# A change to a kernel

A Trainium2 kernel in raw Bass. Each change is traced through the code before it is run; then its result is given, and at the end why.

## The inputs

From the reference program:

~~~python
D_MODEL = 1024
BATCH = 1
SEQ = 512
DEPTH = 2
CHUNK = 64
HEAD_DIM = 64
ROPE_THETA = 10000.0
RMS_EPS = 1e-6
A_Q_HEADS = 8
A_KV_HEADS = 2
A_WINDOW = 128
A_WINDOW_CHUNKS = A_WINDOW // CHUNK
B_HEADS = 4
B_LEFT_CHUNKS = 8
REL_CLIP = 128
C_HEADS = 4
C_BLOCK = 128
D_FF = 2816
CONV_WIDTH = 3
A_Q = A_Q_HEADS * HEAD_DIM
A_KV = A_KV_HEADS * HEAD_DIM
B_HD = B_HEADS * HEAD_DIM
C_HD = C_HEADS * HEAD_DIM
IN_SPLITS = [A_Q, A_KV, A_KV, B_HD, B_HD, B_HD, C_HD, C_HD, C_HD, C_HEADS]
N_IN = sum(IN_SPLITS)
N_BRANCH = 3
kernel_name = "hybrid_gated_swa_chunkrel_fox_convglu"
_drawn_inputs = setup_inputs
def setup_inputs(seed: int = 0) -> dict:
    key = jax.random.key(seed)
    ks = jax.random.split(key, 20)
    f32 = jnp.float32
    def nrm(k, shape, scale):
        return jax.random.normal(k, shape, f32) * scale
    L = DEPTH
    return {
        "x": nrm(ks[0], (BATCH, SEQ, D_MODEL), 1.0),
        "norm1_g": 1.0 + nrm(ks[1], (L, D_MODEL), 0.02),
        "w_in": nrm(ks[2], (L, D_MODEL, N_IN), D_MODEL ** -0.5),
        "b_f": 3.0 + nrm(ks[3], (L, C_HEADS), 0.5),
        "sinks": nrm(ks[4], (L, A_Q_HEADS), 0.5),
        "rel_bias": nrm(ks[5], (L, B_HEADS, 2 * REL_CLIP + 1), 0.1),
        "w_gate": nrm(ks[6], (L, D_MODEL, N_BRANCH * D_MODEL), D_MODEL ** -0.5),
        "b_gate": nrm(ks[7], (L, N_BRANCH * D_MODEL), 0.02),
        "w_br_a": nrm(ks[8], (L, A_Q, D_MODEL), A_Q ** -0.5),
        "w_br_b": nrm(ks[9], (L, B_HD, D_MODEL), B_HD ** -0.5),
        "w_br_c": nrm(ks[10], (L, C_HD, D_MODEL), C_HD ** -0.5),
        "w_out": nrm(ks[11], (L, D_MODEL, D_MODEL), D_MODEL ** -0.5),
        "norm2_g": 1.0 + nrm(ks[12], (L, D_MODEL), 0.02),
        "w_up": nrm(ks[13], (L, D_MODEL, 2 * D_FF), D_MODEL ** -0.5),
        "conv_w": nrm(ks[14], (L, CONV_WIDTH, 2 * D_FF), CONV_WIDTH ** -0.5),
        "conv_b": nrm(ks[15], (L, 2 * D_FF), 0.02),
        "w_down": nrm(ks[16], (L, D_FF, D_MODEL), D_FF ** -0.5),
        "final_g": 1.0 + nrm(ks[17], (D_MODEL,), 0.02),
    }
def setup_inputs(seed=0):
    import zlib
    import numpy as np
    out = dict(_drawn_inputs(seed))
    spreads = {}
    factors = {'norm1_g': 5.404,
     'sinks': 8.0,
     'rel_bias': 6.722,
     'b_gate': 8.0,
     'norm2_g': 2.786,
     'final_g': 2.873}
    for name, (base, spread) in spreads.items():
        noise = np.random.default_rng([zlib.crc32(name.encode()), seed]).standard_normal(out[name].shape)
        drawn = base * np.exp(spread * noise) if base else spread * noise
        out[name] = __import__('jax').numpy.asarray(drawn.astype(out[name].dtype))
    for name, factor in factors.items():
        out[name] = (out[name] * factor).astype(out[name].dtype)
    return out
~~~

## The kernel

This version passes the check below. Parts that the changes do not touch are left out, as marked.

~~~python
from contextlib import ExitStack
import concourse.bass as bass
import numpy as np
from concourse import mybir
F32 = mybir.dt.float32
F32R = mybir.dt.float32r
ACT = mybir.ActivationFunctionType
ALU = mybir.AluOpType
P = 128
L = 2
S = 512
D = 1024
C = D // P
T = S // P
HD = 64
Q_SCALE = HD ** -0.5
# ... lines 17 to 19 left out
REL_CLIP = 128
D_FF = 2816
# ... lines 22 to 27 stand in the diff
LOWEST = -3e38
WARM = 19
RAW = 4
SPL = 2
SLOT = 8 * P
# ... lines 33 to 43 left out
Q_WIN = {0: 0, 1: 1, 2: 2, 3: 3, 6: 4, 7: 5, 10: 6, 11: 7}
# ... lines 45 to 58 left out
STEPS = A_STEPS + [(p, t, s) for p in range(A_PAIRS, PAIRS) for t in range(T) for s in range(2)]
NSTEP = len(STEPS)
# ... lines 61 to 69 left out
def steps_per_unit():
# ... lines 71 to 73 left out
    first = [0] + done[:-1]
# ... lines 75 to 94 left out
NBANK = 4
assert GMIX % NBANK == 0 and NMIX % SPL == 0 and NUP % RAW == 0 and NDOWN % RAW == 0
# ... lines 97 to 106 stand in the diff
    before = min(q, KP) * len(SPLITS_1) + max(0, q - KP) * len(SPLITS_2)
    return before + splits_of(q).index(what) + 1
def order_of(q):
    return SECOND_PASS if q >= KP else FIRST_ENDS if q == KP - 1 else FIRST_PASS
# ... lines 111 to 118 stand in the diff
TILE_AT = {x: i + 1 for i, x in enumerate(TILE_ENDS)}
LAST_ORDER = (2, 3, 0, 1)
def const_array():
    i, j = np.arange(P)[:, None], np.arange(2 * P)[None, :]
# ... lines 123 to 136 left out
    return np.concatenate([parts[n] for n in CONST_AT], 1).astype(np.float32)
# ... lines 138 to 158 left out
TURNED = max(turned_at(i) + width(i) for i in range(NSTEP))
# ... lines 160 to 166 left out
    def __init__(self, sem, per_layer, head=0):
        self.sem, self.per_layer, self.head = sem, per_layer, head
    def at(self, layer, n):
        return layer * self.per_layer + (n + 1 + self.head)
def build(nc, A):
    with ExitStack() as ctx:
        def sb(name, shape, dt=F32):
            return ctx.enter_context(nc.sbuf_tensor(name, shape, dt))
        def under(name, shape, dt):
            with nc.sbuf_tensor(name, shape, dt) as t:
                return t
        def ps(name):
            return ctx.enter_context(nc.psum_tensor(name, [P, S], F32))
        def sem(name):
# ... lines 181 to 186 stand in the diff
        act2_f = under("act2_f", [P, HALVES[0] * 2 * S], F32)
        act2 = sb("act2", [P, HALVES[0], 2, S], F32R)
# ... lines 189 to 191 left out
        raw = sb("raw", [P, RAW, SLOT])
        whi = sb("whi", [P, SPL, SLOT], F32R)
# ... lines 194 to 199 stand in the diff
        prob = [sb(f"prob{i}", [P, S]) for i in range(NPROB)]
        probT_r = under("probT_r", [P, 2 * TURNED], F32R)
        probT = sb("probT", [P, 2, TURNED])
        v_odd = sb("v_odd", [P, CHUNKS // 2 - 1, P])
        tmp = [sb(f"tmp{i}", [P, S]) for i in range(2)]
# ... lines 205 to 211 left out
        first = sb("first", [P, SLOT // 2 + 2 * L * C])
# ... lines 213 to 243 left out
        def pair(x):
            return x.rearrange("p (i n) -> p i n", i=2)
# ... lines 246 to 256 left out
        pads = q[:, :, :].rearrange("p c s -> p (c s)")[:, 0:4 * HP].rearrange("p (i s) -> p i s", i=4)
        hpad = [[pads[:, 2 * i + j, :] for j in range(2)] for i in range(2)]
# ... lines 259 to 265 stand in the diff
                 [hg_flat[:, 0:4 * S], hg_flat[:, 4 * S:8 * S]]]
# ... lines 267 to 275 stand in the diff
        bank_s = [ps("scores0"), ps("scores1")]
        bank_t = ps("turned")
        bank_y = ps("branch")
# ... lines 279 to 285 stand in the diff
        half_in = sem("half_in")
        second_in = sem("second_in")
# ... lines 288 to 306 left out
        ssum_done = signal("ssum_done", 2 * C, C)
# ... lines 308 to 335 left out
        scores = signal("scores", NSTEP, 1)
# ... lines 337 to 356 left out
        hp = signal("hp", 2 * FF)
        pad0 = signal("pad0", 1)
# ... lines 359 to 365 stand in the diff
        glu_lo = signal("glu_lo", FF, 2)
        f_blank = sem("f_blank")
# ... lines 368 to 373 stand in the diff
        last_h = sem("last_h")
        last_l = sem("last_l")
        last_p = sem("last_p")
        tile_a = sem("tile_a")
        copied = sem("copied")
        fold = sem("fold")
# ... lines 380 to 388 left out
        fin_rec = sem("fin_rec")
        gain_row_in = sem("gain_row_in")
# ... lines 391 to 398 stand in the diff
        def gain(row, m):
            return gains[:, dsl(row * C + m, 1)]
        def cpar(l, chunk, what):
            return conv[:, dsl(l * (2 * FF * 4) + chunk * 4 + what, 1)]
# ... lines 403 to 424 left out
        def last_to(q_, what, part):
            ops = (x_ops if what[0] == "x" else w_ops)[q_ % 2][part]
            n = H2 if what[0] == "x" else S
            return {"01": ops[:, 0:2 * n], "23": ops[:, 2 * n:4 * n], "2": ops[:, 2 * n:3 * n], "3": ops[:, 3 * n:4 * n]}[what[1:]]
        def last_from(q_, what):
            if what[0] == "w":
                at = {"w01": 0, "w23": 2 * S, "w2": 2 * S}[what]
# ... lines 432 to 438 stand in the diff
        PAIR0 = (0, HALVES[0])
        def down_order(half):
# ... lines 441 to 447 left out
        def _(sp):
            sp.dma_start(first[:, :], A["first"]).then_inc(half_in, 16)
            def load_x(c):
                sp.dma_start(h[:, c, :], A["x"][:, c, :]).then_inc(x_in_s[c], 16)
            load_x(1)
            load_x(3)
            sp.dma_start(raw[:, 0, SLOT // 2:SLOT], A["w_in"][0, 0, :, SLOT // 2:SLOT]).then_inc(raw_in[0], 16)
# ... lines 455 to 480 left out
                wait_alone(sp, "sp", w_lo.sem, w_lo.at(l, NMIX + f - back))
# ... lines 482 to 493 left out
            def load_layer_head(l):
# ... lines 495 to 499 left out
                sp.dma_start(small[:, :], A["small"][l]).then_inc(small_in, 16)
            def place_forget(l):
                sp.wait_ge(f_lo.sem, f_lo.at(l, 0))
                sp.wait_ge(f_blank, 1)
                for i in range(2):
                    for f in range(4):
                        row = F_ROW[f] + i
                        sp.dma_start(fq[row:row + 1, f, :].bitcast(F32), f_part[i][f:f + 1, :].bitcast(F32)).then_inc(f_rows, 16)
                    for s in range(2):
                        row = F_ROW[s] + 2 + i
                        sp.dma_start(fk[row:row + 33:32, :].bitcast(F32), f_part[i][s:s + 3:2, :].bitcast(F32)).then_inc(f_rows, 16)
            def load_rel(l):
                sp.wait_ge(s_neg.sem, s_neg.at(l, -1))
                sp.dma_start(rel[:, :, :], A["rel"][l]).then_inc(relrow_in, 16)
            def load_down_last(l):
                for q_ in range(2 * KP):
                    if q_ < 2:
                        sp.wait_ge(w_lo.sem, w_lo.at(l, NMIX + NUP - 3 + 2 * q_))
                    elif q_ == 2:
# ... lines 519 to 526 stand in the diff
                for n in range(NMIX):
                    if (l, n) == (0, 1):
                        load_second()
                    elif n > 0:
                        load_mixer(l, n)
                    if l == 0 and n == 2:
                        sp.dma_start(consts[:, :], A["consts"]).then_inc(const_in, 16)
                    if n == 2 - l:
                        load_layer_head(l)
                    if n == 5:
# ... lines 537 to 542 stand in the diff
                    with sp.Fori(1, KP if l == L - 1 else HALVES[half] // 2) as it:
                        for jj in range(2):
                            load_up_pair(l, half, it * 2 + jj, jj)
# ... lines 546 to 551 left out
            for i, t in enumerate(LAST_ORDER):
                for half in range(1 if i == T - 1 else 0, 2):
                    sp.wait_ge(o_fin_v if half else o_fin_a, i + 1)
                    sp.dma_start(A["out"][0, t * P:(t + 1) * P, half * S:(half + 1) * S],
                                 out_st[:, t, half * S:(half + 1) * S]).then_inc(stored, 16)
            sp.wait_ge(stored, 2 * T * 16)
        @block.tensor
        def _(pe):
            mm = nc.tensor.matmul
# ... lines 561 to 767 left out
            def up_pair(l, half, j, jj, first):
                f = UP0[half] + 2 * j
                for i in range(2):
                    pe.wait_ge(w_lo.sem, w_lo.at(l, NMIX + f + i))
                    lead = first and half == 0
                    if not isinstance(j, int) or j >= 2:
                        before = (hp, 2 * (PAIR0[half] + j) + i - NBANK)
                    else:
                        before = (h_mid if half else h_new, C - NBANK + 2 * j + i)
                    up_unit(l, i, before, 2 * jj + i, first=lead and i == 0)
# ... lines 778 to 801 left out
            def tile(q_, x, t, start, stop, to=None, cols=slice(0, S)):
                at = LAST_W[x]
                a, b = [w_ops[q_ % 2][i][:, at + cols.start:at + cols.stop] for i in range(2)]
# ... lines 805 to 813 stand in the diff
                        pe.wait_ge(last_l, split_at(q_, NEEDS[x]))
                        if q_ == 0 and x == "p1":
                            pe.wait_ge(fin_res, 2 * T)
                        if q_ == 0 and x in ("p6", "p4"):
# ... lines 818 to 827 stand in the diff
                ends = (2 * KP - 2, 2 * KP - 1)
                for x in SECOND_PASS[0:2]:
                    for t in range(2):
                        for q_ in ends:
                            pe.wait_ge(last_l, split_at(q_, NEEDS[x]))
                            last = tile(q_, x, t, False, q_ == ends[1])
                        last.then_inc(tile_b, 1)
                for q_ in ends:
                    last = tile(q_, "p3", 0, False, q_ == ends[1])
                last.then_inc(tile_b, 1)
                tile(ends[0], "p3", 1, False, False)
                tile(ends[1], "p3", 1, False, True, cols=slice(0, 2 * P)).then_inc(tile_b, 1)
                pe.wait_ge(fold, FOLD_AT[("p4", 1)])
                tile(ends[1], "p3", 1, True, True, to=bank[2][:, 0:2 * P], cols=slice(2 * P, S)).then_inc(tile_b, 1)
# ... lines 842 to 865 left out
        def _(act):
# ... lines 867 to 908 left out
            def first_square(c):
                if c >= 2:
                    act.wait_ge(ssum_done.sem, c - 1)
                to = ssum if c == 0 else sq[c % 2]
# ... lines 913 to 934 left out
            def split_qk_hi(l, item):
                kind, c, s, to = item
# ... lines 937 to 993 left out
            def rotate(l, n):
# ... lines 995 to 998 left out
                scale = Q_SCALE if n in Q_WIN else 1.0
                for r in range(4):
                    src, sign = (r + 1, -scale) if r % 2 == 0 else (r - 1, scale)
# ... lines 1002 to 1006 left out
            def after(l, n):
# ... lines 1008 to 1010 left out
                if u[0] == "gate":
# ... lines 1012 to 1016 left out
                    fn(t[:, :], t[:, :], ACT.Tanh, scale=0.5, bias=gate_b[:, e:e + 1]).then_inc(gate_t.sem, 1)
# ... lines 1018 to 1023 left out
            def conv_tap2(l, i, jj, pair):
                act.wait_ge(hp.sem, hp.at(l, 2 * pair + i))
                if l == L - 1:
                    act.wait_ge(glu.sem, glu.at(l, pair - 2))
                else:
# ... lines 1029 to 1040 stand in the diff
                    gated(l, half, j - 1, 1 - jj)
            def gated(l, half, j, jj):
# ... lines 1043 to 1049 stand in the diff
                fn(act2[:, dsl(j, 1), 0, :].rearrange("p c s -> p (c s)"), th[jj], ACT.Copy).then_inc(glu_hi.sem, 1)
            def residual_in(dh):
                for t in range(T):
                    act.wait_ge(fin_tr, dh * T + t + 1)
                    fn(y_sum[dh][t], bank_r[t][:, :], ACT.Copy).then_inc(fin_res, 1)
            def last_hi(l, q_, what):
                first = q_ < KP
                s, r = q_ % 2, raw_last[q_ % 3]
                if q_ >= 2:
                    x = {"w01": "p5", "x01": "p6", "x2": "p5", "w23": "p4", "x3": "p4"}[what] if q_ < KP else order_of(q_ - 2)[-1]
                    act.wait_ge(last_p, product_at(q_ - 2, x))
                elif what[0] == "w":
                    act.wait_ge(used.sem, used.at(l, NMIX + NUP - (2 if (q_, what) == (0, "w01") else 1)))
# ... lines 1063 to 1084 stand in the diff
                        for t in range(2):
                            if t == 0:
                                act.wait_ge(tile_a, 1)
# ... lines 1088 to 1093 stand in the diff
                        split_hi_ffn(l, 0, 0, SLOT)
                    elif (l, n) == (0, 0):
                        act.wait_ge(second_in, 16)
                        fn(whi[:, 1, 0:SLOT // 2], raw[:, 1, 0:SLOT // 2], ACT.Copy).then_inc(second_hi, 1)
                        act.wait_ge(raw_in[1], 16)
                        fn(whi[:, 1, SLOT // 2:SLOT], raw[:, 1, SLOT // 2:SLOT], ACT.Copy).then_inc(w_hi.sem, 1)
# ... lines 1100 to 1126 left out
                    if n == QK_UNIT:
                        for item in SPLIT_QK[0]:
# ... lines 1129 to 1134 stand in the diff
                for half in range(1 if l == L - 1 else 2):
                    last = FF - 1 if l == L - 1 else HALVES[half] - 1
# ... lines 1137 to 1139 left out
                    up_pair(l, half, 0, 0, False)
                    if half == 0:
                        root(l, 1)
# ... lines 1143 to 1157 stand in the diff
                        f = DOWN0[half] + u
                        split_hi_ffn(l, f, f % RAW, cols)
                        if u == 0:
                            conv_tap2(l, 0, 1, PAIR0[half] + last)
# ... lines 1162 to 1171 left out
            def square_left(i, t):
                if i > 0:
                    act.wait_ge(fin_left, i)
                act.wait_ge(fold, FOLD_AT[("p7l", t - 2) if t > 1 else ("p2", t)])
# ... lines 1176 to 1219 left out
        def _(dve):
# ... lines 1221 to 1268 left out
            def forget_x(l):
                dve.wait_ge(f_ps.sem, f_ps.at(l, 0))
                for t in range(T):
                    r, c = slice(32 * t, 32 * t + 4), slice(t * P, (t + 1) * P)
                    last = ve.tensor_tensor(f_lin[0:4, c], bank_t[r, 0:P], rt[r, c], ALU.mult)
# ... lines 1274 to 1303 left out
            def split_qk_lo(l, n, item):
                kind, c, s, to = item
# ... lines 1306 to 1416 left out
            def after(l, n):
# ... lines 1418 to 1427 left out
                elif u[0] == "win":
                    i = u[1]
                    if i in ROPE:
                        scale = Q_SCALE if i in Q_WIN else 1.0
# ... lines 1432 to 1450 left out
                elif u[0] == "proj":
# ... lines 1452 to 1469 left out
                    if u[1] == 2:
                        for m in (2 * u[2], 2 * u[2] + 1):
                            dve.wait_ge(m_hi.sem, m_hi.at(l, m))
                            ve.scalar_tensor_tensor(out=act2[:, MERGED_AT[m], 1, :], in0=acc[m], scalar=0.5,
                                                    in1=act2[:, MERGED_AT[m], 0, :].bitcast(F32),
                                                    op0=ALU.mult, op1=ALU.subtract).then_inc(m_lo.sem, 1)
                else:
                    m = u[1]
                    ve.tensor_tensor(h[:, m, :], h[:, m, :], b[:, :], ALU.add).then_inc(h_new.sem, 1)
# ... lines 1479 to 1481 left out
            def hp_evac(l, half, i, j, jj):
                dve.wait_ge(used.sem, used.at(l, NMIX + UP0[half] + 2 * j + i))
                ve.tensor_tensor(hpad[i][jj][:, 2:HP], bank[2 * jj + i][:, :], rt[:, :], ALU.mult).then_inc(hp.sem, 1)
            def taps(l, half, i, j, jj):
                pair = PAIR0[half] + j
                e = 2 * pair + i
                dve.wait_ge(tap2.sem, tap2.at(l, e))
                ve.scalar_tensor_tensor(out=cv[i][jj], in0=hpad[i][jj][:, 1:HP - 1], scalar=cpar(l, i * FF + pair, 1),
                                        in1=cv[i][jj], op0=ALU.mult, op1=ALU.add).then_inc(tap1.sem, 1)
                dve.wait_ge(tap1.sem, tap1.at(l, e))
                ve.scalar_tensor_tensor(out=cv[i][jj], in0=hpad[i][jj][:, 0:S], scalar=cpar(l, i * FF + pair, 0),
                                        in1=cv[i][jj], op0=ALU.mult, op1=ALU.add).then_inc(tap0.sem, 1)
# ... lines 1494 to 1507 stand in the diff
                to = act2[:, dsl(j, 1), :, :].rearrange("p c i s -> p (c i) s")
                ve.tensor_tensor(to[:, 1, :], th[jj], to[:, 0, :].bitcast(F32), ALU.subtract).then_inc(glu_lo.sem, 1)
            def down_evac(l, half, u, m):
# ... lines 1511 to 1513 left out
                ve.tensor_tensor(h[:, m, :], h[:, m, :], bank[m % NBANK][:, :],
                                 ALU.add).then_inc(h_new.sem if half else h_mid.sem, 1)
            def up_pair(l, half, j, jj, before, before2):
                f = UP0[half] + 2 * j
                if not (half == 0 and isinstance(j, int) and j == 0):
                    split_lo_ffn(l, f, 2 * jj, SLOT)
                if before2 and l < L - 1:
                    gated_lo(l, half, j - 2, jj)
                elif before and not before2 and half == 0:
                    dve.wait_ge(pad0.sem, pad0.at(l, 0))
                    dve.wait_ge(rt_done.sem, rt_done.at(l, 1))
                    hp_evac(l, half, 0, 0, 0)
                if before:
                    taps(l, half, 0, j - 1, 1 - jj)
                    hp_evac(l, half, 1, j - 1, 1 - jj)
                elif half == 1:
                    down_evac(l, 0, 2 * C - 1, C - 1)
                if not before and half == 0:
                    sum_lo(l, 1)
                else:
                    split_lo_ffn(l, f + 1, 2 * jj + 1, SLOT)
                if before:
                    gated(l, half, j - 1, 1 - jj)
                if before or half == 1:
                    hp_evac(l, half, 0, j, jj)
                else:
                    reciprocal_rms(l, 1)
                    ve.memset(pads[:, :, 0:2], 0.0).then_inc(pad0.sem, 1)
            def last_lo(q_, what):
# ... lines 1543 to 1568 stand in the diff
                    ve.tensor_tensor(y_sum[dh][i], y_sum[dh][i], what,
                                     ALU.subtract if x == "p4" else ALU.add).then_inc(fold, 1)
            def down_last(l, last):
                late = list(LATE_FOLDS)
                for q_ in range(2 * KP):
# ... lines 1574 to 1583 stand in the diff
                    if q_ > KP:
                        for x, t in late[0:2]:
                            fold_in(x, t)
                        late = late[2:]
            def halve_gate_bias(l):
                dve.wait_ge(small_in, 16 * l + 16)
                ve.tensor_scalar(gate_b[:, :], small[:, 0:3 * C], 0.5, None, ALU.mult).then_inc(half_b.sem, 1)
            for l in range(L):
                for n in range(NMIX):
                    if n + 1 == NMIX:
                        split_lo_ffn(l, 0, 0, SLOT)
                    elif (l, n) == (0, 0):
                        dve.wait_ge(second_hi, 1)
                        ve.tensor_tensor(wlo[:, 1, 0:SLOT // 2], raw[:, 1, 0:SLOT // 2],
                                         whi[:, 1, 0:SLOT // 2].bitcast(F32), ALU.subtract).then_inc(second_lo, 1)
                        dve.wait_ge(w_hi.sem, w_hi.at(0, 1))
                        ve.tensor_tensor(wlo[:, 1, SLOT // 2:SLOT], raw[:, 1, SLOT // 2:SLOT],
                                         whi[:, 1, SLOT // 2:SLOT].bitcast(F32), ALU.subtract).then_inc(w_lo.sem, 1)
# ... lines 1602 to 1654 left out
                    if n not in ROPE:
# ... lines 1656 to 1672 stand in the diff
                        split_lo_ffn(l, f, f % RAW, HALVES[half] // 2 * P)
                        if u == 0:
                            gated_lo(l, half, last - 1, 0)
                            taps(l, half, 0, last, 1)
# ... lines 1677 to 1718 left out
        def _(pool):
            def add_square(m, ready, own):
                if m == 0:
                    wait_alone(pool, "pool", sq_done.sem, ready)
                    nc.gpsimd.tensor_copy(ssum[:, :], sq[0][:, :]).then_inc(ssum_done.sem, 1)
                else:
                    pool.wait_ge(sq_done.sem, ready)
                    pool.wait_ge(ssum_done.sem, own)
                    nc.gpsimd.tensor_tensor(ssum[:, :], ssum[:, :], sq[m % 2][:, :], ALU.add).then_inc(ssum_done.sem, 1)
# ... lines 1728 to 1731 left out
            for l in range(L):
                for e in range(2):
                    if (l, e) == (L - 1, 1):
# ... lines 1735 to 1772 stand in the diff
                nc.gpsimd.tensor_tensor(y_gained[t], y_sum[0][t], gain_row[:, 0:S], ALU.mult).then_inc(fin_yg, 1)
def kernel(**inputs):
# ... lines 1775 to 1799 left out
    down = tiles(a["w_down"], P).reshape(L, C, P, FF, P)
    halves = [down[:, :, :, 0:HALVES[0]], down[:, :, :, HALVES[0]:]]
# ... lines 1802 to 1808 stand in the diff
        "w_br_a": tiles(a["w_br_a"][:, heads], 2 * P), "w_br_b": tiles(a["w_br_b"], 2 * P),
        "w_br_c": tiles(a["w_br_c"], 2 * P), "w_out": tiles(a["w_out"], P), "w_up": tiles(a["w_up"], P),
        "w_down0": downs[0], "w_down1": downs[1], "w_last1": last1, "w_last2": last2,
        "first": np.concatenate([tiles(w_in, P)[0, 0, :, 0:SLOT // 2], chunks(norms).reshape(P, -1)], 1),
# ... lines 1813 to 1818 left out
    aps = {}
# ... lines 1820 to 1825 stand in the diff
    return r.results[0]["out_0"]
~~~

## The check

Each version is built for the chip and then run in the instruction-level simulator with its race detector on. The run must end, and the outputs must be finite and agree with the reference within bounds. A version can fail by a data race, a semaphore race, a deadlock, NaN or inf, wrong values, a read of memory that it has not written, or a refusal by the build. The simulator fills memory that was never written with NaN and refuses most reads of bytes that still belong to an earlier tile.

## Change 1, to the kernel above

~~~diff
--- before.py
+++ after.py
@@ -22,6 +22,7 @@
 FF = D_FF // P
 HALVES = (12, 10)
 KP = FF // 2
+STAGE_UNIT = 55
 FIRST_PASS, SECOND_PASS = ("p1", "p5", "p6", "p4"), ("p7", "p2", "p3")
 FIRST_ENDS = ("p1", "p6", "p5", "p4")
 NEG = -1e30
@@ -97,10 +98,10 @@
 Q_A11, Q_S2, Q_A12, Q_A22 = range(4)
 H2 = S // 2
 LAST_W = {"p1": 0, "p5": S, "p6": 2 * S, "p4": 3 * S, "p2": 0, "p3": S, "p7": 2 * S}
-LAST_X = {"p1": 0, "p6": H2, "p5": 2 * H2, "p4": 3 * H2, "p3": 0, "p7": H2, "p2": 2 * H2}
+LAST_X = {"p1": 0, "p6": H2, "p5": 2 * H2, "p4": 3 * H2, "p2": 0, "p7": H2, "p3": 2 * H2}
 SPLITS_1 = ("w01", "x01", "x2", "w23", "x3")
 SPLITS_2 = ("w2", "x01", "w01", "x2")
-NEEDS = {"p1": "x01", "p5": "x2", "p6": "w23", "p4": "x3", "p7": "x01", "p2": "x2", "p3": "x2"}
+NEEDS = {"p1": "x01", "p5": "x2", "p6": "w23", "p4": "x3", "p7": "x01", "p2": "w01", "p3": "x2"}
 def splits_of(q):
     return SPLITS_1 if q < KP else SPLITS_2
 def split_at(q, what):
@@ -111,8 +112,8 @@
 def product_at(q, x):
     before = min(q, KP) * len(FIRST_PASS) + max(0, q - KP) * len(SECOND_PASS)
     return before + order_of(q).index(x) + 1
-FOLDS = [("u", 0), ("u", 1), ("v", 0), ("v", 1)]
-LATE_FOLDS = [("w", 0), ("w", 1), ("u21", 0), ("u21", 1), ("v12", 0), ("v12", 1), ("v22", 0), ("v22", 1), ("p4", 0), ("p4", 1)]
+FOLDS = [("u", 0), ("u", 1)]
+LATE_FOLDS = [(x, t) for x in ("p4", "w21", "w22", "p5", "u12") for t in range(2)]
 END_FOLDS = [("p7l", 0), ("p7r", 0), ("p7l", 1), ("p7r", 1), ("p2", 0), ("p2", 1), ("p3", 0), ("p3", 1), ("p3h", 1)]
 FOLD_AT = {x: i + 1 for i, x in enumerate(FOLDS + LATE_FOLDS + END_FOLDS)}
 TILE_ENDS = [("p7", 0), ("p7", 1), ("p2", 0), ("p2", 1), ("p3", 0), ("p3", 1), ("p3h", 1)]
@@ -181,6 +182,7 @@
             return ctx.enter_context(nc.semaphore(name))
         def signal(name, per_layer, head=0):
             return Signal(sem(name), per_layer, head)
+        dsl = bass.ds
         h = sb("h", [P, C, S])
         hg_f = under("hg_f", [P, 2 * C * S], F32)
         hg = sb("hg", [P, 2, C, S], F32R)
@@ -194,6 +196,7 @@
         wlo = sb("wlo", [P, SPL, SLOT], F32R)
         rt = sb("rt", [P, S])
         tab = sb("tab", [P, 2, S])
+        s1_f = under("s1_f", [P, 5 * S], F32)
         fq = sb("fq", [P, 4, S], F32R)
         fk = sb("fk", [P, S], F32R)
         rel = sb("rel", [P, 4, S])
@@ -259,7 +262,8 @@
         cv = [[k[:, 2 * i + j, :] for j in range(2)] for i in range(2)]
         th = [v[:, j].rearrange("p t d -> p (t d)") for j in range(2)]
         x_raw = act2_f[:, 0:FF * S].rearrange("p (c s) -> p c s", s=S)
-        q_flat = q[:, :, :].rearrange("p c s -> p (c s)")
+        x_four = act2_f[:, 0:FF * S].rearrange("p (k i n) -> p k i n", i=4, n=H2)
+        s1_all = s1_f[:, :].rearrange("p (k n) -> p k n", n=H2)
         hg_flat = hg[:, :, :, :].rearrange("p i c s -> p (i c s)")
         raw_flat = raw[:, :, :].rearrange("p r n -> p (r n)")
         w_ops = [[whi[:, :, :].rearrange("p s n -> p (s n)"), wlo[:, :, :].rearrange("p s n -> p (s n)")],
@@ -267,9 +271,12 @@
         x_ops = [[probT_r[:, 0:2 * S], probT_r[:, 2 * S:4 * S]], [hg_flat[:, 8 * S:10 * S], hg_flat[:, 10 * S:12 * S]]]
         raw_last = [raw_flat[:, 0:4 * S], raw_flat[:, 4 * S:8 * S], hg_f[:, 12 * S:16 * S]]
         def x_quarter(p, i, n=1):
-            return act2_f[:, (4 * p + i) * H2:(4 * p + i + n) * H2]
+            return x_four[:, dsl(p, 1), i:i + n, :].rearrange("p k i n -> p (k i n)")
         def s1_of(p):
-            return act2_f[:, FF * S + p * H2:FF * S + (p + 1) * H2] if p < 4 else q_flat[:, 8 * S - (KP - p) * H2:8 * S - (KP - p - 1) * H2]
+            if isinstance(p, int) and p == KP - 1:
+                return act2_f[:, FF * S:FF * S + H2]
+            return s1_all[:, dsl(p, 1), :].rearrange("p k n -> p (k n)")
+        staged = [s1_f[:, :], probT[:, :, :].rearrange("p i n -> p (i n)")]
         w_sum, v_sum = [k[:, t, :] for t in range(2)], [k[:, 2 + t, :] for t in range(2)]
         u_sum = [v[:, t].rearrange("p t d -> p (t d)") for t in range(2)]
         bank = [ps(f"dense{i}") for i in range(NBANK)]
@@ -279,7 +286,7 @@
         bank_r = [bank_s[0], bank_s[1], bank_t, bank_y]
         junk_r = tmp[1][:, :]
         bank_of = {"p1": bank_s, "p5": [bank_t, bank_y], "p6": bank[0:2], "p4": bank[2:4],
-                   "p7": bank_s, "p2": [bank_t, bank_y], "p3": bank[0:2]}
+                   "p2": bank_s, "p3": [bank_t, bank_y], "p7": bank[0:2]}
         raw_in = [sem(f"raw_in{i}") for i in range(RAW)]
         warm = sem("warm")
         late_in = sem("late_in")
@@ -359,7 +366,6 @@
         tap2 = signal("tap2", 2 * FF)
         tap1 = signal("tap1", 2 * FF)
         tap0 = signal("tap0", 2 * FF)
-        tanh = signal("tanh", FF)
         silu = signal("silu", FF)
         glu = signal("glu", FF)
         glu_hi = signal("glu_hi", FF)
@@ -368,6 +374,8 @@
         f_rows = sem("f_rows")
         wf_zero = sem("wf_zero")
         last_in = [sem(f"last_in{i}") for i in range(3)]
+        staged_in = sem("staged_in")
+        staged_out = sem("staged_out")
         pair_sum = sem("pair_sum")
         w_sums = sem("w_sums")
         x_sums = sem("x_sums")
@@ -391,8 +399,7 @@
         o_fin_v = sem("o_fin_v")
         o_fin_a = sem("o_fin_a")
         stored = sem("stored")
-        dsl = bass.ds
-        past_wait = {e: sem(f"past_wait_{e}") for e in ("sp", "dve", "pool")}
+        past_wait = {e: sem(f"past_wait_{e}") for e in ("sp", "dve", "pool", "act")}
         def wait_alone(eng, name, sem_, value):
             eng.wait_ge(sem_, value)
             eng.sem_inc(past_wait[name], 1)
@@ -432,7 +439,7 @@
                 return raw_last[q_ % 3][:, at:at + (S if what == "w2" else 2 * S)]
             if q_ < KP:
                 return {"x01": x_quarter(q_, Q_A11, 2), "x2": s1_of(q_), "x3": x_quarter(q_, Q_A22)}[what]
-            return tmp[q_ % 2][:, :] if what == "x01" else x_quarter(q_ - KP, Q_A12)
+            return x_quarter(q_ - KP, *(Q_A12, 2) if what == "x01" else (Q_A11,))
         block = ctx.enter_context(nc.Block())
         UP0 = (0, 2 * HALVES[0] + 2 * C)
         DOWN0 = (2 * HALVES[0], 2 * FF + 2 * C)
@@ -519,8 +526,15 @@
                         sp.wait_ge(used.sem, used.at(l, NMIX + NUP - 1))
                     else:
                         sp.wait_ge(last_l, split_at(q_ - 3, "w23" if q_ - 3 < KP else "w01"))
-                    src = A["w_last1"][q_] if q_ < KP else A["w_last2"][q_ - KP]
-                    sp.dma_start(raw_last[q_ % 3][:, 0:4 * S if q_ < KP else 3 * S], src).then_inc(last_in[q_ % 3], 16)
+                    to = raw_last[q_ % 3]
+                    p = q_ % KP
+                    if q_ < KP:
+                        sp.dma_start(to[:, 0:S], A["w_last1"][p, :, 0:S]).then_inc(last_in[q_ % 3], 16)
+                        sp.wait_ge(staged_out, 16 * p + 16)
+                        sp.dma_start(to[:, S:4 * S], A["w_sums"][p, :, 0:3 * S]).then_inc(last_in[q_ % 3], 16)
+                    else:
+                        sp.dma_start(to[:, 2 * S:3 * S], A["w_sums"][p, :, 3 * S:4 * S]).then_inc(last_in[q_ % 3], 16)
+                        sp.dma_start(to[:, 0:2 * S], A["w_last2"][p]).then_inc(last_in[q_ % 3], 16)
                     if q_ == KP:
                         sp.dma_start(gain_row, A["gain_row"]).then_inc(gain_row_in, 16)
             for l in range(L):
@@ -537,6 +551,9 @@
                         load_rel(l)
                     if n == 19:
                         place_forget(l)
+                    if (l, n) == (L - 1, STAGE_UNIT - 4):
+                        sp.wait_ge(scores.sem, scores.at(l, NSTEP - 1))
+                        sp.dma_start(staged[0][:, 0:4 * S], A["w_last1"][0]).then_inc(staged_in, 16)
                 for half in range(1 if l == L - 1 else 2):
                     for j in range(2):
                         load_up_pair(l, half, j, j)
@@ -805,9 +822,9 @@
                 at = LAST_X[x] + t * P
                 x_hi, x_lo = [x_ops[q_ % 2][i][:, at:at + P] for i in range(2)]
                 to = bank_of[x][t][:, cols] if to is None else to
-                mm(to, x_hi, a, start=start, stop=False)
-                mm(to, x_hi, b, start=False, stop=False)
-                return mm(to, x_lo, a, start=False, stop=stop)
+                mm(to, x_hi, a, start=start, stop=False, skip_group_check=True)
+                mm(to, x_hi, b, start=False, stop=False, skip_group_check=True)
+                return mm(to, x_lo, a, start=False, stop=stop, skip_group_check=True)
             def down_last(l):
                 for q_ in range(2 * KP - 2):
                     for x in order_of(q_):
@@ -818,10 +835,10 @@
                             pe.wait_ge(hp.sem, hp.at(l, NUP - 3 if x == "p6" else NUP - 1))
                         for t in range(2):
                             if q_ == KP and x == "p7":
-                                pe.wait_ge(copied, t + 1)
+                                pe.wait_ge(fold, FOLD_AT[("u", t)])
                             elif q_ == KP:
-                                pe.wait_ge(fold, FOLD_AT[("v" if x == "p2" else "u", t)])
-                            last = tile(q_, x, t, q_ in (0, KP), q_ == KP - 1)
+                                pe.wait_ge(copied, 1 + t + (2 if x == "p3" else 0))
+                            last = tile(q_, x, t, q_ == 0, q_ == KP - 1)
                             if q_ == KP - 1 and t == 0:
                                 last.then_inc(tile_a, 1)
                         last.then_inc(last_p, 1)
@@ -1029,12 +1046,14 @@
                     act.wait_ge(glu_lo.sem, glu_lo.at(l, pair - 2))
                 fn(cv[i][jj], hpad[i][jj][:, 2:HP], ACT.Identity, scale=cpar(l, i * FF + pair, 2),
                    bias=cpar(l, i * FF + pair, 3)).then_inc(tap2.sem, 1)
-            def up_pair(l, half, j, jj, before):
+            def up_pair(l, half, j, jj, before, store=None):
                 f, pair = UP0[half] + 2 * j, PAIR0[half] + j
                 if not (half == 0 and isinstance(j, int) and j == 0):
                     split_hi_ffn(l, f, 2 * jj, SLOT)
                 if before:
                     conv_tap2(l, 0, 1 - jj, pair - 1)
+                if store is not None:
+                    store_staged(store, staged[1])
                 if before or half == 1:
                     split_hi_ffn(l, f + 1, 2 * jj + 1, SLOT)
                 if before:
@@ -1043,7 +1062,7 @@
                 pair = PAIR0[half] + j
                 conv_tap2(l, 1, jj, pair)
                 act.wait_ge(tap0.sem, tap0.at(l, 2 * pair))
-                fn(th[jj], cv[0][jj], ACT.Tanh, scale=0.5).then_inc(tanh.sem, 1)
+                fn(th[jj], cv[0][jj], ACT.Silu).then_inc(silu.sem, 1)
                 if l == L - 1:
                     return
                 act.wait_ge(glu.sem, glu.at(l, pair))
@@ -1063,22 +1082,30 @@
                 elif q_ == 1:
                     act.wait_ge(used.sem, used.at(l, NMIX + NUP - 1))
                 if what[0] == "w":
-                    act.wait_ge(last_in[q_ % 3], 16 * (q_ // 3 + 1))
-                    act.wait_ge(w_sums, 3 * q_ + (1 if what == "w01" else 3) if first else 3 * KP + q_ - KP + 1)
+                    act.wait_ge(last_in[q_ % 3], 32 * (q_ // 3 + 1))
                 elif first and what != "x3":
                     act.wait_ge(pair_sum, 2 * q_ + 2)
                 elif first:
                     act.wait_ge(glu.sem, glu.at(l, 2 * q_ + 1))
                 elif what == "x01":
                     act.wait_ge(x_sums, q_ - KP + 1)
+                if (q_, what) == (0, "x01"):
+                    act.wait_ge(staged_out, 16 * KP)
                 fn(last_to(q_, what, 0), last_from(q_, what), ACT.Copy).then_inc(last_h, 1)
+            def load_staged(p):
+                wait_alone(act, "act", staged_out, 16 * p)
+                act.dma_start(staged[1][:, 0:4 * S], A["w_last1"][dsl(p, 1)].rearrange("u p n -> p (u n)")).then_inc(staged_in, 16)
+            def store_staged(p, to):
+                wait_alone(act, "act", w_sums, 4 * p + 4)
+                act.dma_start(A["w_sums"][dsl(p, 1)].rearrange("u p n -> p (u n)"), to[:, S:5 * S]).then_inc(staged_out, 16)
             def down_last(l, last):
-                conv_tap2(l, 0, 1, last)
                 for q_ in range(2 * KP):
                     for what in splits_of(q_):
                         last_hi(l, q_, what)
-                        if (q_, what) == (0, "w23"):
-                            gated(l, 0, last, 1)
+                    if q_ == 1:
+                        conv_tap2(l, 0, 1, last)
+                    if q_ == 2:
+                        gated(l, 0, last, 1)
                     if q_ == 2:
                         fn(stat[:, 1, 0:1], eps, ACT.Sqrt)
                     if q_ == KP:
@@ -1088,6 +1115,12 @@
                             else:
                                 act.wait_ge(last_p, product_at(KP - 1, "p1"))
                             fn(w_sum[t], bank_s[t][:, :], ACT.Copy).then_inc(copied, 1)
+                        for t in range(2):
+                            if t == 0:
+                                act.wait_ge(tile_a, 1 + FIRST_ENDS.index("p5"))
+                            else:
+                                act.wait_ge(last_p, product_at(KP - 1, "p5"))
+                            fn(v_sum[t], bank_of["p5"][t][:, :], ACT.Copy).then_inc(copied, 1)
             for l in range(L):
                 for n in range(NMIX):
                     if n + 1 == NMIX:
@@ -1129,6 +1162,8 @@
                             split_qk_hi(l, item)
                     for i in range(N_STEPS[n]):
                         attention_step(l, STEP0[n] + i)
+                    if (l, n) == (L - 1, STAGE_UNIT + 2):
+                        store_staged(0, staged[0])
                 split_hi_ffn(l, 1, 1, SLOT)
                 after(l, NMIX - 1)
                 act.wait_ge(late_in, 16)
@@ -1143,15 +1178,20 @@
                     up_pair(l, half, 1, 1, True)
                     if l == L - 1:
                         residual_in(0)
+                        act.wait_ge(ssum_done.sem, ssum_done.at(l, C - 1))
+                        load_staged(1)
                         up_pair(l, half, 2, 0, True)
                         residual_in(1)
-                        up_pair(l, half, 3, 1, True)
-                    with act.Fori(2 if l == L - 1 else 1, KP if l == L - 1 else HALVES[half] // 2) as it:
+                        up_pair(l, half, 3, 1, True, 1)
+                        with act.Fori(2, KP) as it:
+                            load_staged(it)
+                            up_pair(l, half, it * 2, 0, True)
+                            up_pair(l, half, it * 2 + 1, 1, True, it)
+                        down_last(l, last)
+                        continue
+                    with act.Fori(1, HALVES[half] // 2) as it:
                         for jj in range(2):
                             up_pair(l, half, it * 2 + jj, jj, True)
-                    if l == L - 1:
-                        down_last(l, last)
-                        continue
                     cols = HALVES[half] // 2 * P
                     done = [None, None]
                     for u, m, part in down_order(half):
@@ -1494,14 +1534,10 @@
             def gated(l, half, j, jj):
                 pair = PAIR0[half] + j
                 taps(l, half, 1, j, jj)
-                dve.wait_ge(tanh.sem, tanh.at(l, pair))
-                ve.scalar_tensor_tensor(out=th[jj], in0=th[jj], scalar=1.0, in1=cv[0][jj],
-                                        op0=ALU.add, op1=ALU.mult).then_inc(silu.sem, 1)
                 dve.wait_ge(silu.sem, silu.at(l, pair))
                 dve.wait_ge(tap0.sem, tap0.at(l, 2 * pair + 1))
                 to = x_raw[:, dsl(pair, 1), :].rearrange("p c s -> p (c s)") if l == L - 1 else th[jj]
-                ve.scalar_tensor_tensor(out=to, in0=th[jj], scalar=0.5, in1=cv[1][jj],
-                                        op0=ALU.mult, op1=ALU.mult).then_inc(glu.sem, 1)
+                ve.tensor_tensor(to, th[jj], cv[1][jj], ALU.mult).then_inc(glu.sem, 1)
             def gated_lo(l, half, j, jj):
                 pair = PAIR0[half] + j
                 dve.wait_ge(glu_hi.sem, glu_hi.at(l, pair))
@@ -1543,26 +1579,47 @@
                 dve.wait_ge(last_h, split_at(q_, what))
                 ve.tensor_tensor(last_to(q_, what, 1), last_from(q_, what), last_to(q_, what, 0).bitcast(F32),
                                  ALU.subtract).then_inc(last_l, 1)
+            def weight_sums(p, at):
+                b11, t1, t2, t4, t3 = [at[:, i * S:(i + 1) * S] for i in range(5)]
+                wait_alone(dve, "dve", staged_in, 16 * p + 16)
+                ve.tensor_tensor(t3, t2, t1, ALU.subtract).then_inc(w_sums, 1)
+                wait_alone(dve, "dve", w_sums, 4 * p + 1)
+                ve.tensor_tensor(t1, t1, b11, ALU.subtract).then_inc(w_sums, 1)
+                wait_alone(dve, "dve", w_sums, 4 * p + 2)
+                ve.tensor_tensor(t2, t2, t1, ALU.subtract).then_inc(w_sums, 1)
+                wait_alone(dve, "dve", w_sums, 4 * p + 3)
+                ve.tensor_tensor(t4, t2, t4, ALU.subtract).then_inc(w_sums, 1)
+            def activation_sums(l, p):
+                if isinstance(p, int) and p == 0:
+                    dve.wait_ge(staged_out, 16)
+                wait_alone(dve, "dve", glu.sem, glu.at(l, 2 * p + 1))
+                ve.tensor_tensor(s1_of(p), x_quarter(p, Q_S2), x_quarter(p, Q_A22), ALU.add).then_inc(pair_sum, 1)
+                wait_alone(dve, "dve", pair_sum, 2 * p + 1)
+                ve.tensor_tensor(x_quarter(p, Q_S2), s1_of(p), x_quarter(p, Q_A11), ALU.subtract).then_inc(pair_sum, 1)
+            def second_activations(p):
+                dve.wait_ge(last_l, split_at(p, "x3"))
+                four = x_four[:, p, :, :]
+                ve.tensor_tensor(four[:, Q_A11:Q_A22 + 1:Q_A22, :], four[:, Q_A12:Q_A22 + 1, :],
+                                 four[:, Q_S2:Q_S2 + 1, :].to_broadcast([P, 2, H2]), ALU.subtract).then_inc(x_sums, 1)
             def fold_in(x, t):
-                dest = {"w": (0, t), "u21": (0, 2 + t), "v12": (1, t), "v22": (1, 2 + t), "p4": (0, 2 + t),
+                dest = {"w21": (0, 2 + t), "w22": (1, 2 + t), "u12": (1, t), "p5": (1, 2 + t), "p4": (0, 2 + t),
                         "p7l": (0, 2 + t), "p7r": (1, 2 + t), "p2": (0, t), "p3": (1, t)}
-                add = {"w": w_sum, "u21": u_sum, "v12": v_sum, "v22": v_sum}
-                after = {"v": "u", "u21": "u", "v12": "v", "v22": "v", "p4": "u21", "p7l": "p4", "p7r": "v22",
-                         "p2": "w", "p3": "v12"}
+                add = {"w21": w_sum, "w22": w_sum, "u12": u_sum, "p5": v_sum}
+                after = {"w21": "p4", "p7l": "w21", "p5": "w22", "p7r": "p5", "u12": "u", "p3": "u12"}
                 if x in after:
                     dve.wait_ge(fold, FOLD_AT[(after[x], t)])
-                source = {"u": "p6", "v": "p5", "p4": "p4"}.get(x)
+                source = {"u": "p6", "p4": "p4"}.get(x)
                 if source and t == 0:
                     dve.wait_ge(tile_a, 1 + FIRST_ENDS.index(source))
                 elif source:
                     dve.wait_ge(last_p, product_at(KP - 1, source))
+                elif x == "p5":
+                    dve.wait_ge(copied, 3 + t)
                 elif x[0] == "p":
                     dve.wait_ge(tile_b, TILE_AT[(x[0:2], t)])
                 if x == "u":
                     dve.wait_ge(copied, t + 1)
                     ve.tensor_tensor(u_sum[t], w_sum[t], bank_of["p6"][t][:, :], ALU.add).then_inc(fold, 1)
-                elif x == "v":
-                    ve.tensor_tensor(v_sum[t], u_sum[t], bank_of["p5"][t][:, :], ALU.add).then_inc(fold, 1)
                 else:
                     dh, i = dest[x]
                     what = add[x][t] if x in add else bank_of[x[0:2]][t][:, :]
@@ -1574,10 +1631,15 @@
                     for what in splits_of(q_):
                         last_lo(q_, what)
                         if (q_, what) == (0, "x2"):
-                            taps(l, 0, 0, last, 1)
                             hp_evac(l, 0, 1, last, 1)
+                    if q_ < KP:
+                        second_activations(q_)
                     if q_ == 1:
+                        taps(l, 0, 0, last, 1)
+                    if q_ == 2:
                         gated(l, 0, last, 1)
+                    if q_ == 3:
+                        activation_sums(l, KP - 1)
                     if q_ == KP:
                         for x, t in FOLDS:
                             fold_in(x, t)
@@ -1656,17 +1718,28 @@
                         after(l, n)
                     if n + 1 < NMIX:
                         ahead(l, n + 1)
+                    if (l, n) == (L - 1, STAGE_UNIT):
+                        weight_sums(0, staged[0])
                 dve.wait_ge(late_in, 16)
                 for half in range(1 if l == L - 1 else 2):
                     last = FF - 1 if l == L - 1 else HALVES[half] - 1
                     up_pair(l, half, 0, 0, False, False)
                     up_pair(l, half, 1, 1, True, False)
-                    with dve.Fori(1, KP if l == L - 1 else HALVES[half] // 2) as it:
+                    if l == L - 1:
+                        up_pair(l, half, 2, 0, True, True)
+                        weight_sums(1, staged[1])
+                        up_pair(l, half, 3, 1, True, True)
+                        activation_sums(l, 0)
+                        with dve.Fori(2, KP) as it:
+                            up_pair(l, half, it * 2, 0, True, True)
+                            weight_sums(it, staged[1])
+                            up_pair(l, half, it * 2 + 1, 1, True, True)
+                            activation_sums(l, it - 1)
+                        down_last(l, last)
+                        continue
+                    with dve.Fori(1, HALVES[half] // 2) as it:
                         for jj in range(2):
                             up_pair(l, half, it * 2 + jj, jj, True, True)
-                    if l == L - 1:
-                        down_last(l, last)
-                        continue
                     done = None
                     for u, m, part in down_order(half):
                         f = DOWN0[half] + u
@@ -1735,38 +1808,6 @@
                         continue
                     for m in range(C):
                         add_square(m, sq_done.at(l, e * C + m), ssum_done.at(l, e * C + m - 1))
-            def activation_sums(l, p):
-                pool.wait_ge(glu.sem, glu.at(l, 2 * p + 1))
-                nc.gpsimd.tensor_tensor(s1_of(p), x_quarter(p, Q_S2), x_quarter(p, Q_A22), ALU.add).then_inc(pair_sum, 1)
-                pool.wait_ge(pair_sum, 2 * p + 1)
-                nc.gpsimd.tensor_tensor(x_quarter(p, Q_S2), s1_of(p), x_quarter(p, Q_A11), ALU.subtract).then_inc(pair_sum, 1)
-            def first_sums(q_):
-                b11, t1, t2, t4 = [raw_last[q_ % 3][:, i * S:(i + 1) * S] for i in range(4)]
-                pool.wait_ge(last_in[q_ % 3], 16 * (q_ // 3 + 1))
-                nc.gpsimd.tensor_tensor(t1, t1, b11, ALU.subtract).then_inc(w_sums, 1)
-                pool.wait_ge(w_sums, 3 * q_ + 1)
-                nc.gpsimd.tensor_tensor(t2, t2, t1, ALU.subtract).then_inc(w_sums, 1)
-                pool.wait_ge(w_sums, 3 * q_ + 2)
-                nc.gpsimd.tensor_tensor(t4, t2, t4, ALU.subtract).then_inc(w_sums, 1)
-            def second_sums(q_):
-                p = q_ - KP
-                b22, t3 = [raw_last[q_ % 3][:, i * S:(i + 1) * S] for i in (1, 2)]
-                pool.wait_ge(last_in[q_ % 3], 16 * (q_ // 3 + 1))
-                nc.gpsimd.tensor_tensor(t3, b22, t3, ALU.subtract).then_inc(w_sums, 1)
-                if p >= 2:
-                    pool.wait_ge(last_l, split_at(q_ - 2, "x01"))
-                nc.gpsimd.tensor_tensor(pair(tmp[q_ % 2][:, :]), pair(x_quarter(p, Q_A12, 2)),
-                                        x_quarter(p, Q_S2).unsqueeze(1).to_broadcast([P, 2, H2]),
-                                        ALU.subtract).then_inc(x_sums, 1)
-            for p in range(KP - 1):
-                activation_sums(L - 1, p)
-            for q_ in range(2 * KP):
-                if q_ < KP:
-                    first_sums(q_)
-                else:
-                    second_sums(q_)
-                if q_ == 2:
-                    activation_sums(L - 1, KP - 1)
             pool.wait_ge(gain_row_in, 16)
             for i, t in enumerate(LAST_ORDER):
                 pool.wait_ge(fold, FOLD_AT[("p7l", t - 2) if t > 1 else ("p2", t)])
@@ -1802,7 +1843,7 @@
     downs = [d.reshape(L, C, P, 2, -1).swapaxes(2, 3).reshape(L, 2 * C, P, -1) for d in halves]
     last = a["w_down"][L - 1].reshape(KP, 2, P, 2, S)
     last1 = np.concatenate([last[:, i, :, j] for i, j in ((0, 0), (0, 1), (1, 1), (1, 0))], 2)
-    last2 = np.concatenate([last[:, i, :, j] for i, j in ((1, 0), (1, 1), (0, 1))], 2)
+    last2 = np.concatenate([last[:, i, :, j] for i, j in ((1, 0), (1, 1))], 2)
     arrays = {
         "x": chunks(a["x"][0]).swapaxes(1, 2),
         "w_in": tiles(w_in, P), "w_v": w_v, "w_f": w_f, "w_gate": tiles(a["w_gate"], P),
@@ -1820,6 +1861,7 @@
     for name, x in arrays.items():
         arrays[name] = np.ascontiguousarray(x)
         aps[name] = nc.dram_tensor(f"in_{name}", x.shape, F32, kind="ExternalInput").ap()
+    aps["w_sums"] = nc.dram_tensor("w_sums", (KP, P, 4 * S), F32, kind="Internal").ap()
     aps["out"] = nc.dram_tensor("out_0", (1, S, D), F32, kind="ExternalOutput").ap()
     build(nc, aps)
     r = run_bass_kernel_spmd(nc, [{f"in_{n}": x for n, x in arrays.items()}], core_ids=[0])
~~~

### Trace

1. The hunks, in order.
 - Constants: `STAGE_UNIT`; `LAST_X` swaps p2 and p3; `NEEDS["p2"]` becomes `"w01"`; fold lists are rewritten.
 - Buffers: `s1_f` lies under `fq`/`fk` (5*S); `x_four`, `s1_all` and `staged` (`s1_f`, `probT`) are views; `x_quarter` and `s1_of` accept register indices.
 - `bank_of`: p2 on `bank_s`, p3 on `bank_t`/`bank_y`, p7 on `bank[0:2]`.
 - Semaphores: `tanh` leaves; `staged_in`, `staged_out` and `past_wait_act` arrive.
 - SP: two loads per `last_in` slot, the weight sums coming from DRAM `w_sums`; one staging load.
 - PE: `skip_group_check`, no restart at `q_ == KP`, new `fold`/`copied` waits.
 - ScalarE: Silu for Tanh, `load_staged`, `store_staged`, p5 copies to `v_sum`.
 - VectorE: `weight_sums`, `activation_sums`, `second_activations`, new folds. Pool: those sums removed.
 - Host: `last2` loses its third block; `w_sums` is an Internal DRAM tensor.

2. Is the algebra kept? `w_last1[p]` is b11, b12, b22, b21. `weight_sums` makes t3 = b22-b12, T1 = b12-b11, T2 = b22-T1, T4 = T2-b21. The store `to[:, S:5 * S]` writes T1, T2, T4, T3. SP loads b11, then `0:3 * S` (T1, T2, T4), which matches `LAST_W` p1, p5, p6, p4. The second pass loads T3 at 2S and b21, b22 at 0 and S, which matches p7, p2, p3. `second_activations` writes quarter 0 = A12-S2 (S4) and quarter 3 = A22-S2 (S3). `x01` then takes quarters 2 and 3 (A12 for p2, S3 for p7) and `x2` takes quarter 0 (S4 for p3). Each matches the new `LAST_X`.

3. Are the outputs complete? With no restart the banks end as P1+P2, P5+P3 and P6+P7. C11 takes p2. C12 takes u_sum (P1+P6) and P5+P3. C21 takes -P4, P1 and P6+P7. C22 takes P1, the P5 copy and P6+P7. All four are right. Accumulating after `stop=True` is sound, since the Trainium skill's PSUM page says `last_mm` has no effect and a matmul without `first_mm` adds where the bit is set.

4. Can the staging semaphores be met by mixed increments? `load_staged(p)` waits `staged_out` 16*p. `weight_sums(p)` waits `staged_in` 16*p+16 and raises `w_sums` to 4*p+4, and `store_staged(p)` waits for that. For p=1: 16, 32, 8, then the store brings 32. For p=5: 80, 96, 24, 96. For p=10: 160, 176, 44, 176 = 16*KP. One load or store is in flight at a time, so this closes. The two DMAs on `last_in` are waited for as `32 * (q_ // 3 + 1)`, the full total, and the next pair for that slot waits on `last_l` of `q_ - 3`.

5. Do `probT` and `s1_f` have free bytes? The first split into `x_ops[0]` waits `staged_out` 16*KP. `activation_sums(0)` waits `staged_out` 16 before writing over `staged[0]`. `s1_all` has 2560/256 = 10 rows for p 0 to 9, and p=10 goes to `act2_f` at FF*S, inside 24*S. The width of `probT` (2*TURNED against 2560) and the place of the last attention step hang on lines left out.

6. Does the conv tail deadlock? ScalarE runs `conv_tap2(l, 0, 1, last)` after q 1 and VectorE's `taps` follows at q 1. `gated` stands at q 2 on both, and `activation_sums(l, KP - 1)` at q 3. PE's q 0 waits need `hp`, which `hp_evac` supplies after x2 of q 0. No cycle appears. Silu(x) times cv1 equals the old half of x(1+tanh(x/2)) times cv1. `th[jj]` is rewritten only after `glu` of pair-2, which `conv_tap2` waits for.

7. Are the PSUM handovers ordered at `q_ == KP`? p7 waits fold u for t, the reader of the P6 bank. p2 waits `copied` 1+t, and p3 waits `copied` 3+t. ScalarE copies `bank_s` and then the p5 banks in that order, after `tile_a` 1 and 3 or `last_p`. `v_sum` overlays `cv`, whose last use is before `glu` of the last pair, and x3 of q 10 waits for that `glu`. This closes.

8. Is `second_activations(p)` safe? It waits `last_l` at x3 of p, so the hi and lo reads of that pair have ended. Quarter 3 is read and written at the same elements. ScalarE reads the results after `x_sums`.

9. Does every second-pass product wait for its operands? For q 11 to 19 the loop does `pe.wait_ge(last_l, split_at(q_, NEEDS[x]))`: p7 waits x01, p2 waits w01, p3 waits x2. `SPLITS_2` is w2, x01, w01, x2, so each is enough.

10. The last two steps, `ends` = 20 and 21, have their own code. The waits stand only in `for x in SECOND_PASS[0:2]`, that is, p7 and p2. After it comes `for q_ in ends: last = tile(q_, "p3", 0, False, q_ == ends[1])` with no wait, and `tile` has none either. What orders p3's operand at q 21? `last_l` counts 11*5 = 55 for the first pass and 4 per later q. q 20 ends at 55+36+4 = 95. For q 21, w2 is 96, x01 97, w01 98, x2 99. p2's wait was x2 (99) before the change and is w01 (98) now. p3's moving weights, from w01, are covered. Its stationary, `LAST_X["p3"]` = 2*H2, is the x2 operand, which moved there in this change.

11. Could something else supply count 99? For q 20, x2 is 95, below 98, so that read is covered. For q 21, `last_hi(21, "x2")` waits only for the last product of q 19, and `last_lo` follows on `last_h`. Neither waits for nor is waited for by PE's p3. The later `pe.wait_ge(fold, FOLD_AT[("p4", 1)])` comes after the reads, and that fold runs on VectorE at q 12. So the writes to `x_ops[1][0]` and `x_ops[1][1]`, columns 2*H2 to 3*H2, are unordered with `tile(21, "p3", ...)`. On one schedule PE would read S4 of q 19.

12. Weighing: steps 2 to 8 close on the printed lines, apart from the hidden widths. The fault of steps 10 and 11 is a missing order in memory, present whatever the timing. A race detector should report it: PE reads of the x2 operand of q 21 against the ScalarE or VectorE write. Wrong values would be the second symptom. The forecast is a data race.

Verdict before the run: it fails with a data race (chance of passing: 5 in 100).

### Result

The version failed with a data race.

~~~text
RaceCondition: Single-core race (core 0)
READ(hg) without proper synchronization with prior op WRITE(hg) which is Activation instruction #1063, but this READ is only synchronized with Activation instructions through #1062.
Prior Instruction I-9365 : ACT Activation wait:S[last_p]>=71 out=[dt.float32r@hg_set+4608:[[8192, 128], [1, 256]]] in=[dt.float32@act2_f_set+10240:[[12288, 128], [1, 256]], 0, 1, 0] func=ActivationFunctionType.Copy  update:S[last_h]++1
Current Instruction I-6918 :  PE Matmult out=[dt.float32@turned_set:[[512, 128], [1, 512]]] in=[dt.float32r@hg_set+512:[[8192, 128], [1, 512]], dt.float32r@hg_set+4608:[[8192, 128], [1, 128]]] start_tensor_calc=False stop_tensor_calc=False tile_size=(128, 128) tile_position=(0, 0) 
~~~

## Trying a fix

Steps 10 and 11 found it. ACT #1063, writing `hg_set+4608` from `act2_f_set+10240`, is q 21's x2 copy; its `last_p` 71 is q 19's last product. The PE read into `turned_set` is p3, t 0, synchronized only through #1062. It needs `last_l` 99; p2 now waits 98. Waiting at p3 keeps p2's earlier start.

~~~diff
--- before.py
+++ after.py
@@ -851,4 +851,5 @@
                         last.then_inc(tile_b, 1)
                 for q_ in ends:
+                    pe.wait_ge(last_l, split_at(q_, NEEDS["p3"]))
                     last = tile(q_, "p3", 0, False, q_ == ends[1])
                 last.then_inc(tile_b, 1)
~~~

The new waits are 95 and 99. Count 99 follows both the high and the low x2 write of q 21, so all later p3 tiles are covered by PE order. Its producers need only `last_p` 71, which the main loop has already supplied, so no cycle arises. No count or space changes. The remaining risk is a fault in the end folds or left-out lines that the race hid; the traced algebra makes a pass likely. Chance of passing: 90 in 100.

The patched version passed the check.

The run confirms that the wait at p3 clears the reported race and that the values stay within bounds; the patched version was not run on a chip. The patch cures the fault. Of its two waits, 95 adds nothing, because p2's wait for 98 already covers it; 99 is the missing one. It gives up the start of step 21's p3 products, and of step 20's p3 product for t 1 behind them, before step 21's x2 split; step 20's p3 product for t 0 and p2 may still start before it.

## Why change 1 failed

The rule is that the Trainium skill's overview lets engines synchronize only through semaphores, so each PE read of an operand that another engine wrote must follow a wait, its own or an earlier one in PE's order, that orders it after the operand's last write. Before the change, p2's wait for `"x2"` on step 21 covered p3, issued after it in PE's order. A chip is exposed as well: PE could read step 19's S4 (not run).

The trace in hindsight. The forecast was right. Steps 10 and 11 decided it, and they hold. The message names the ScalarE hi copy, one of the two writes that step 11 listed. Step 5 left the width of `probT` and the place of the last attention step open, as it said; step 6's hp counts lean on `NUP`, whose definition is left out. The patched version passes with waits added at p3 alone, so these doubts bring no failure in the simulator.

To carry over. When an operand moves to a later-produced slot and a neighbour's wait is weakened, check every copy of the consuming loop, above all a peeled tail in which a later product relied on the earlier product's wait.
